# A change to a kernel

A Trainium2 kernel in raw Bass. Each change is traced through the code before it is run; then its result is given, and at the end why.

## The inputs

From the reference program:

~~~python
D_MODEL = 1024
BATCH = 1
SEQ = 2048
DEPTH = 1
GRID_W = 64
CTX_LEN = 256
ROPE_THETA = 10000.0
Q_BLOCK = 128
EPS = 1e-6
MLA_HEADS = 6
MLA_NOPE = 64
MLA_ROPE = 32
MLA_V = 64
MLA_Q_RANK = 256
MLA_KV_RANK = 128
GQA_HEADS = 6
GQA_KV_HEADS = 2
GQA_HEAD_DIM = 64
CONV_WIDTH = 256
D_FF = 4 * D_MODEL
MLA_OUT = MLA_HEADS * MLA_V
GQA_OUT = GQA_HEADS * GQA_HEAD_DIM
MIX_WIDTH = MLA_OUT + GQA_OUT + CONV_WIDTH
GQA_KV_W = GQA_KV_HEADS * GQA_HEAD_DIM
KV_COLS = MLA_KV_RANK + MLA_ROPE + 2 * GQA_KV_W
Q_COLS = MLA_Q_RANK + GQA_HEADS * GQA_HEAD_DIM
IN_COLS = KV_COLS + Q_COLS + 3 * CONV_WIDTH
ALPHA = (2.0 * DEPTH) ** 0.25
BETA = (8.0 * DEPTH) ** -0.25
N_MOD = 6
kernel_name = "hybrid_mla_gqa_shortconv_dit_trunk"
_drawn_inputs = setup_inputs
def setup_inputs(seed: int = 0) -> dict:
    key = jax.random.key(seed)
    ks = jax.random.split(key, 24)
    nrm = jax.random.normal
    f32 = jnp.float32
    d = D_MODEL
    return {
        "x": nrm(ks[0], (BATCH, SEQ, d), f32),
        "c": nrm(ks[1], (BATCH, d), f32),
        "ctx": nrm(ks[2], (BATCH, CTX_LEN, d), f32),
        "c_ctx": nrm(ks[3], (d,), f32),
        "w_ada": nrm(ks[4], (DEPTH, d, N_MOD * d), f32) * (0.5 * d ** -0.5),
        "b_ada": nrm(ks[5], (DEPTH, N_MOD * d), f32) * 0.01,
        "w_in": nrm(ks[6], (DEPTH, d, IN_COLS), f32) * d ** -0.5,
        "g_cq": 1.0 + 0.1 * nrm(ks[7], (DEPTH, MLA_Q_RANK), f32),
        "w_uq": nrm(ks[8], (DEPTH, MLA_Q_RANK, MLA_HEADS * (MLA_NOPE + MLA_ROPE)), f32) * MLA_Q_RANK ** -0.5,
        "g_ckv": 1.0 + 0.1 * nrm(ks[9], (DEPTH, MLA_KV_RANK), f32),
        "w_ukv": nrm(ks[10], (DEPTH, MLA_KV_RANK, MLA_HEADS * (MLA_NOPE + MLA_V)), f32) * MLA_KV_RANK ** -0.5,
        "g_qn": 1.0 + 0.1 * nrm(ks[11], (DEPTH, GQA_HEAD_DIM), f32),
        "g_kn": 1.0 + 0.1 * nrm(ks[12], (DEPTH, GQA_HEAD_DIM), f32),
        "w_conv": nrm(ks[13], (DEPTH, 3, CONV_WIDTH), f32) * 3.0 ** -0.5,
        "w_o": nrm(ks[14], (DEPTH, MIX_WIDTH, d), f32) * (BETA * MIX_WIDTH ** -0.5),
        "ln1_g": 1.0 + 0.1 * nrm(ks[15], (DEPTH, d), f32),
        "ln1_b": 0.02 * nrm(ks[16], (DEPTH, d), f32),
        "w_mlp1": nrm(ks[17], (DEPTH, d, D_FF), f32) * d ** -0.5,
        "w_mlp2": nrm(ks[18], (DEPTH, D_FF, d), f32) * (BETA * D_FF ** -0.5),
        "ln2_g": 1.0 + 0.1 * nrm(ks[19], (DEPTH, d), f32),
        "ln2_b": 0.02 * nrm(ks[20], (DEPTH, d), f32),
    }
def setup_inputs(seed=0):
    import zlib
    import numpy as np
    out = dict(_drawn_inputs(seed))
    spreads = {}
    factors = {'ctx': 8.0,
     'c_ctx': 8.0,
     'b_ada': 6.302,
     'g_cq': 8.0,
     'w_uq': 7.373,
     'g_ckv': 8.0,
     'g_qn': 8.0,
     'g_kn': 8.0,
     'ln1_b': 2.875,
     'ln2_b': 2.957}
    for name, (base, spread) in spreads.items():
        noise = np.random.default_rng([zlib.crc32(name.encode()), seed]).standard_normal(out[name].shape)
        drawn = base * np.exp(spread * noise) if base else spread * noise
        out[name] = __import__('jax').numpy.asarray(drawn.astype(out[name].dtype))
    for name, factor in factors.items():
        out[name] = (out[name] * factor).astype(out[name].dtype)
    return out
~~~

## The kernel

This version passes the check below. Parts that the changes do not touch are left out, as marked.

~~~python
from contextlib import ExitStack
import numpy as np
import concourse.bass as bass
from concourse import mybir
F32 = mybir.dt.float32
F32R = mybir.dt.float32r
ACT = mybir.ActivationFunctionType
ALU = mybir.AluOpType
AX = mybir.AxisListType
P = 128
D = 1024
T = 2048
CTX = 256
KEYS = CTX + T
KD = D // P
TT = T // P
CT = CTX // P
KT = KEYS // P
HM = 6
HG = 6
HKV = 2
DH = 64
NOPE, ROPE = 64, 32
# ... lines 24 to 30 left out
NCOL = O_CC + CW
BANKS = [(0, 416), (416, 384), (800, 512), (1312, 512)]
NORM = NCOL - 3 * CW - O_CKV
QB = 512
# ... lines 35 to 43 left out
def stage_modulate(nc, g, a):
    with ExitStack() as ctx:
        sb = lambda n, s, d=F32: ctx.enter_context(nc.sbuf_tensor(n, s, d))
        sem = lambda n: early_semaphore(nc, g, n)
        SLOTS = 4
# ... lines 49 to 51 left out
        rows = [sb(f"w_in_rows{i}", [P, NCOL]) for i in range(2)]
        en = sb("cond_e", [P, KD * 2])
        row_sb = sb("ada_rows", [2, NM])
        row_ps = ctx.enter_context(nc.psum_tensor("ada_row_ps", [2, NM], F32))
        ps = ctx.enter_context(nc.psum_tensor("ada_ps", [P, 512], F32))
        const_in, e_done, silu_step = sem("m_const_in"), sem("m_e"), sem("m_silu_step")
        w_in = [sem(f"m_w_in{s}") for s in range(SLOTS)]
# ... lines 59 to 61 left out
        w_hi_set, w_lo_set, xt_in = sem("m_w_hi"), sem("m_w_lo"), sem("m_xt_in")
# ... lines 63 to 141 left out
        sb = lambda n, s, d=F32: ctx.enter_context(nc.sbuf_tensor(n, s, d))
        ps = lambda n, s: ctx.enter_context(nc.psum_tensor(n, s, F32))
        sem = lambda n: early_semaphore(nc, g, "p_" + n)
# ... lines 145 to 188 left out
        def schedule(eng, split, work, out, in_halves=False, between=lambda: None):
# ... lines 190 to 448 left out
def stage_expand(nc, g, a):
    with ExitStack() as ctx:
        sb = lambda n, s, d=F32: ctx.enter_context(nc.sbuf_tensor("e_" + n, s, d))
        ps = lambda n, s: ctx.enter_context(nc.psum_tensor("e_" + n, s, F32))
        sem = lambda n: ctx.enter_context(nc.semaphore("e_" + n))
# ... lines 454 to 478 left out
        raw = lambda t: t.bitcast(F32)
# ... lines 480 to 595 left out
        def _(pe):
            pe.wait_ge(ckv_in[0], 32)
            def products(out, parts):
                for q, (sh, sl, mh, ml) in enumerate(parts):
                    for m, (x, y) in enumerate(((sh, mh), (sh, ml), (sl, mh))):
                        mm = nc.tensor.matmul(out, x, y, start=(q == 0 and m == 0), stop=(q == len(parts) - 1 and m == 2))
# ... lines 602 to 621 left out
            for b in range(NQB):
# ... lines 623 to 635 left out
                for t in range(b * VG, (b + 1) * VG) if b < NVG else ():
                    need(pe, v_set, t - 1)
                    k = slice(t * P, (t + 1) * P)
                    products(v_ps[:, t % 2, 0:HM * DH], [(ckv_hi[:, k], ckv_lo[:, k], ukv_hi[:, 384:], ukv_lo[:, 384:])]).then_inc(v_done, 1)
                    maxima(maxima_at(b, "v", t % VG))
            maxima(last_maxima)
BLK = 2 * QB
MAX_CHUNKS = [(k, min(QB, KEYS - k)) for k in range(0, KEYS, QB)]
MAX_ITEMS = [(s, k) for s in range(BLK // P) for k in range(len(MAX_CHUNKS))]
LOADS_G, LOADS_FIRST = 7, 4
def load_first_heads(eng, g, h, done):
    raw = lambda t: t.bitcast(F32)
    kv = h // (HG // HKV)
    rows, krows = slice(h * DH, (h + 1) * DH), slice(kv * DH, (kv + 1) * DH)
    for part in (slice(0, DH), slice(DH, P)):
        eng.dma_start(raw(g.gk_hh[part, :]), g.kg[0][krows]).then_inc(done, 16)
    for half, part in enumerate((slice(0, DH), slice(DH, P))):
        eng.dma_start(raw(g.gq_hl[part, :]), g.qg[half][rows]).then_inc(done, 16)
def load_heads(eng, g, h, done):
    raw = lambda t: t.bitcast(F32)
    kv = h // (HG // HKV)
    rows, krows = slice(h * DH, (h + 1) * DH), slice(kv * DH, (kv + 1) * DH)
    eng.dma_start(raw(g.gk_lo[0:DH, :]), g.kg[1][krows]).then_inc(done, 16)
    eng.dma_start(raw(g.gq_hm[0:DH, :]), g.qg[0][rows]).then_inc(done, 16)
    eng.dma_start(g.gv[:, :, :], g.vg[kv]).then_inc(done, 16)
# ... lines 661 to 669 stand in the diff
        PER_HEAD = 2 * NBLK
        NSB = HM * PER_HEAD
        BATCH = 6
        NBATCH = KT // BATCH
        NPF = 10
        DVE_STEPS = (9, 10, 11, 15, 16, 17)
        POOL_STEPS = (0, 1, 2, 3, 4, 5, 6, 7, 8, 12, 13, 14)
        NDA, NPA = len(DVE_STEPS) - 1, len(POOL_STEPS)
# ... lines 678 to 683 stand in the diff
        v = [sb("v0", [P, KT, DH]), g.gv]
        pf = [sb(f"pf{i}", [P, BLK]) for i in range(NPF)]
# ... lines 686 to 704 stand in the diff
        NI = len(ITEMS)
        QUOTA, AHEAD = (36, 36, 44, 44), 14
        upto = [NI]
        for b in range(NSB):
            upto.append(min(upto[-1] + QUOTA[b % PER_HEAD] + (AHEAD if b == 0 else 0), NI * NSB))
        done_by = lambda b, kt: upto[b] + (upto[b + 1] - upto[b]) * min(kt, KT - 1) // (KT - 1)
        items_of = lambda b, kt: range(done_by(b, kt), done_by(b, kt + 1))
# ... lines 712 to 717 stand in the diff
        mx_done, mx_read, col_set, row_done, row_set = (sem(n) for n in ("mx_done", "mx_read", "col_set", "row_done", "row_set"))
        added_d, added_p, acc_set = sem("added_d"), sem("added_p"), sem("acc_set")
        o_copied, den_done, rden_set, nrm_set, o_hi_set, o_lo_set, o_stored = (sem(n) for n in (
            "o_copied", "den_done", "rden_set", "nrm_set", "o_hi_set", "o_lo_set", "o_stored"))
        wa_in = sem("wa_in")
        cv_in = [sem(f"cv_in{i}") for i in range(2)]
        cv_step, cv_set, cv_stored = sem("cv_step"), sem("cv_set"), sem("cv_stored")
        ada_done, ada_set = sem("ada_done"), sem("ada_set")
        block = ctx.enter_context(nc.Block())
        raw = lambda t: t.bitcast(F32)
# ... lines 728 to 731 left out
        def _(sp):
            sp.dma_start(raw(mk_hi[NOPE:QK, :]), g.kpe[0]).then_inc(in_mh, 16)
            sp.dma_start(raw(mk_lo[NOPE:QK, :]), g.kpe[1]).then_inc(in_mh, 16)
            def load_m(h):
                rows = slice(h * NOPE, (h + 1) * NOPE)
                for part, (k, q, done) in enumerate(((mk_hi, mq_hi, in_mh), (mk_lo, mq_lo, in_ml))):
                    sp.dma_start(raw(k[0:NOPE, :]), g.kn[part][rows]).then_inc(done, 16)
                    sp.dma_start(raw(q[0:NOPE, :]), g.qn[part][rows]).then_inc(done, 16)
                    for r in range(2):
                        sp.dma_start(raw(q[NOPE + 16 * r:NOPE + 16 * (r + 1), :]), g.qr[part][r][h * 16:(h + 1) * 16]).then_inc(done, 16)
                sp.dma_start(v[0][:, :, :], g.vm[h]).then_inc(in_mv, 16)
            def load_wa(i):
                col = (M0 + MT * i) * P
                sp.dma_start(wa[:, :, :], a["w_ada"][:, col:col + MT * P].rearrange("(k p) c -> p k c", p=P)).then_inc(wa_in, 16)
            def load_part(n):
                (c, q), s = PARTS[n], n % 2
                first, last = q * CQ - 1, (q + 1) * CQ + 1
# ... lines 749 to 753 left out
            def store_part(n):
                c, q = PARTS[n]
                sp.wait_ge(cv_set, n + 1)
                for part, t in enumerate((c_hi, c_lo)):
                    tiles = slice(q * CQ // P, (q + 1) * CQ // P)
                    sp.dma_start(g.mix[part][tiles, :, 6 + c, :].rearrange("s p t -> p s t"), by_tile(raw(t[:, :]))).then_inc(cv_stored, 16)
            def store(b):
                h = head_of(b) + (0 if is_mla(b) else HM)
                row = slice((h % 2) * DH, (h % 2 + 1) * DH)
                sp.wait_ge(o_lo_set, b + 1)
                for part, t in enumerate((o_hi, o_lo)):
                    for half in range(2):
                        cols = cols_of(b, half)
                        tiles = slice(cols.start // P, cols.stop // P)
                        sp.dma_start(g.mix[part][tiles, row, h // 2, :].rearrange("s p t -> p s t"), by_tile(raw(t[half * DH:(half + 1) * DH, :]))).then_inc(o_stored, 16)
# ... lines 769 to 772 left out
            for b in range(NSB):
                i = head_of(b)
                if b % PER_HEAD == 0 and i:
                    sp.wait_ge(pv_done, NBATCH * b)
                    load_m(i)
                if b % PER_HEAD == NBLK and i + 1 < HM:
                    sp.wait_ge(pv_done, NBATCH * b)
                    load_first_heads(sp, g, i + 1, in_g)
                    load_heads(sp, g, i + 1, in_g)
                if b:
                    store(b - 1)
                if b - 1 in MOD_BLOCKS[:-1]:
                    n = MOD_BLOCKS.index(b - 1)
                    sp.wait_ge(ada_done, 2 * n + 1)
                    load_wa(n + 1)
                if b and part_in(b - 1) is not None:
                    n = part_in(b - 1)
                    store_part(n)
                    if n + 2 < len(PARTS):
# ... lines 792 to 802 stand in the diff
                return added_d, b * NDA + max(steps_of(b, DVE_STEPS, kt) - 1, 1)
            return added_p, b * NPA + max(steps_of(b, POOL_STEPS, kt) - 1, 1)
        @block.gpsimd
        def _(pool):
            nc.gpsimd.memset(cp[0][:, 0:1], 0.0).then_inc(cv_step, 1)
# ... lines 808 to 811 left out
            def conv(n, k):
                (c, q), s = PARTS[n], n % 2
                tap = lambda j: g.gcol[:, 3 + 3 * c + j:4 + 3 * c + j].to_broadcast([P, CQ])
# ... lines 815 to 839 left out
            for b in range(NSB):
                acc, n, part = acc_p[b % 2], 0, part_in(b)
                for j, kt in enumerate(POOL_STEPS):
                    if j == 0:
                        continue
                    pool.wait_ge(exped, b * KT + kt + 1)
# ... lines 846 to 852 left out
                    nc.gpsimd.tensor_tensor(acc[:, :], left[:, :], pf[(b * KT + kt) % NPF][:, :], ALU.add).then_inc(added_p, 1)
# ... lines 854 to 860 left out
        def _(act):
            def row(b):
                for r in range(2):
                    act.wait_ge(row_done, 2 * b + r + 1)
                    if is_mla(b):
                        nc.scalar.activation(mq_hi[QK:QK + 1, cols_of(b, r)], mx[r][QK:QK + 1, :], ACT.Copy).then_inc(row_set, 1)
                    else:
                        nc.scalar.activation(gq_hm[DH:DH + 1, cols_of(b, r)], mx[r][DH:DH + 1, :], ACT.Copy).then_inc(row_set, 1)
            def copy_o(b):
                act.wait_ge(pv_done, NBATCH * (b + 1))
                need(act, nrm_set, b)
                nc.scalar.activation(o_sb[:, :], o_ps[:, :], ACT.Copy).then_inc(o_copied, 1)
            def high(b):
                act.wait_ge(nrm_set, b + 1)
# ... lines 875 to 880 stand in the diff
                    n = b * KT + kt
                    act.wait_ge(scored, n + 1)
                    if n >= NPF:
                        act.wait_ge(pv_done, (n - NPF) // BATCH + 1)
                        act.wait_ge(*den_added(*divmod(n - NPF, KT)))
# ... lines 886 to 891 stand in the diff
            high(NSB - 1)
        @block.vector
        def _(dve):
            nc.vector.memset(raw(mcol[1][:, :, :]), 0.0).then_inc(consts, 1)
# ... lines 896 to 907 left out
            def den_add(b, kt):
# ... lines 909 to 912 left out
                dve.wait_ge(exped, b * KT + kt + 1)
# ... lines 914 to 920 left out
                nc.vector.tensor_tensor(acc[:, :], left[:, :], pf[(b * KT + kt) % NPF][:, :], ALU.add).then_inc(added_d, 1)
# ... lines 922 to 929 left out
            def low(b):
                dve.wait_ge(o_hi_set, b + 1)
                need(dve, o_stored, 64 * b)
                nc.vector.tensor_tensor(o_lo[:, :], o_nrm[:, :], o_hi[:, :], ALU.subtract).then_inc(o_lo_set, 1)
            columns(0)
            nc.vector.memset(raw(mcol[0][:, :, :]), 0.0)
            nc.vector.memset(raw(mk_hi[QK:QK + 1, :]), 1.0).then_inc(consts, 1)
            dve.wait_ge(consts, 2)
            for b in range(NSB):
                for kt in range(KT):
# ... lines 940 to 942 left out
                            columns(b + 1)
                    if kt == BATCH - 1 and b:
# ... lines 945 to 950 stand in the diff
                    if b in MOD_BLOCKS:
                        i = MOD_BLOCKS.index(b)
                    if b in MOD_BLOCKS and kt == ADA_COPY:
                        dve.wait_ge(ada_done, 2 * i + 1)
                        nc.vector.tensor_copy(ada_row[:, :], t_ps[:, :]).then_inc(ada_set, 1)
                    if b in MOD_BLOCKS and kt == ADA_ADD:
                        dve.wait_ge(ada_done, 2 * i + 2)
                        m = slice(M0 + i * MT, M0 + (i + 1) * MT)
                        nc.vector.tensor_tensor(g.mods[:, m, :], t_ps[:, 0:2 * MT].rearrange("p (m c) -> p m c", c=2),
                                                g.b_ada[:, m, None].to_broadcast([P, MT, 2]), ALU.add).then_inc(ada_set, 1)
            normalise(NSB - 1)
            low(NSB - 1)
            dve.wait_ge(ada_set, 2 * len(MOD_BLOCKS))
            nc.vector.tensor_scalar(g.mods[:, 32:40, :], g.mods[:, 32:40, :], 1.0, None, ALU.add).then_inc(ada_set, 1)
        @block.tensor
        def _(pe):
            def item(c):
# ... lines 968 to 970 left out
                for row in range(NSB):
                    if c in (upto[row], upto[row] + 1):
                        pe.wait_ge(row_set, 2 * row + c % 2 + 1)
# ... lines 974 to 978 left out
                first = (b % NBLK) * BLK + s * P
# ... lines 980 to 982 left out
            def lay_row(b):
                pe.wait_ge(col_set, b + 1)
                need(pe, mx_read, upto[b] - NI)
                for r in range(2):
                    for s in range(4):
                        mm = nc.tensor.matmul(mx[r][:, s * P:(s + 1) * P], mcol[0 if is_mla(b) else 1][:, 4 * r + s], g.minus_ident_r[:, :],
                                              start=True, stop=True)
                    mm.then_inc(row_done, 1)
            def scores(b, kt, half, beside):
# ... lines 992 to 1004 left out
                for m, (x, y) in enumerate(ops):
                    mm = nc.tensor.matmul(out, x, y, start=(m == 0), stop=(m == len(ops) - 1))
# ... lines 1007 to 1012 left out
            def values(b, kt):
# ... lines 1014 to 1019 left out
                for half in range(2):
                    mm = nc.tensor.matmul(o_ps[half * DH:(half + 1) * DH, :], v[0 if is_mla(b) else 1][:, kt], pf[n % NPF][:, half * QB:(half + 1) * QB],
# ... lines 1022 to 1024 left out
            def denominators(b):
                pe.wait_ge(added_p, NPA * (b + 1))
                need(pe, nrm_set, b)
                pe.wait_ge(ada_set, 2 * sum(1 for m in MOD_BLOCKS if m <= b))
                for half in range(2):
                    mm = nc.tensor.matmul(t_ps[half * DH:(half + 1) * DH, :], g.ones[:, 0:DH], acc_p[b % 2][:, half * QB:(half + 1) * QB],
                                          start=True, stop=True, skip_group_check=True)
                mm.then_inc(den_done, 1)
            def modulations(i):
                pe.wait_ge(wa_in, 16 * (i + 1))
                need(pe, nrm_set, MOD_BLOCKS[i])
                for k in range(KD):
                    mm = ada_strip(nc, g, t_ps, wa, k)
                mm.then_inc(ada_done, 1)
            def modulation_columns(i):
                pe.wait_ge(ada_set, 2 * i + 1)
                for c in range(MT):
                    mm = nc.tensor.matmul(t_ps[:, 2 * c:2 * c + 2], ada_row[:, c * P:(c + 1) * P], g.sel[:, :], start=True, stop=True)
                mm.then_inc(ada_done, 1)
            lay_row(0)
            for b in range(NSB):
                i = MOD_BLOCKS.index(b) if b in MOD_BLOCKS else None
                for kt in range(KT):
                    for half in range(2):
                        scores(b, kt, half, items_of(b, kt))
                    if i is not None and kt == ADA_TURN:
                        modulation_columns(i)
                    if kt == KT - 1 and b + 1 < NSB:
                        lay_row(b + 1)
                    if kt % BATCH == BATCH - 1:
                        if kt == BATCH - 1 and b:
                            denominators(b - 1)
                        for s in range(kt - BATCH + 1, kt + 1):
# ... lines 1058 to 1064 stand in the diff
                              start=True, stop=True)
    return mm
ORDER = (3, 5, 2, 4, 1, 7, 6)
LEFT = {1: ("11", "22", 1), 2: ("21", "22", 1), 3: ("11", None, 0), 4: ("22", None, 0), 5: ("11", "12", 1), 6: ("21", "11", -1), 7: ("12", "22", -1)}
RIGHT = {1: ("11", "22", 1), 2: ("11", None, 0), 3: ("12", "22", -1), 4: ("21", "11", -1), 5: ("22", None, 0), 6: ("11", "12", 1), 7: ("21", "22", 1)}
NP = len(ORDER)
SLOTS = 8
DIRECT = 3
SUMS = {side: [pos for pos, i in enumerate(ORDER) if table[i][1]] for side, table in (("left", LEFT), ("right", RIGHT))}
def slot_of(j):
    return (4 + j) % SLOTS
def plus(sign):
    return ALU.add if sign > 0 else ALU.subtract
def right_parts(u, i):
    quarter = {"11": u[0][:, 0:4], "21": u[0][:, 4:8], "12": u[1][:, 0:4], "22": u[1][:, 4:8]}
    first, second, sign = RIGHT[i]
    return quarter[first], quarter.get(second), sign
# ... lines 1082 to 1087 left out
def stage_mix(nc, g, a):
    with ExitStack() as ctx:
        sb = lambda n, s, d=F32: ctx.enter_context(nc.sbuf_tensor("o_" + n, s, d))
        ps = lambda n, s: ctx.enter_context(nc.psum_tensor("o_" + n, s, F32))
# ... lines 1092 to 1104 stand in the diff
        RING, SUM_RING = 3, 2
        ring_hi, ring_lo = ([sb(f"ring_{n}{e}", [P, 512], F32R)[:, :] for e in range(RING)] for n in ("hi", "lo"))
# ... lines 1107 to 1120 stand in the diff
        x1_stored = [sem(f"x1_stored{i}") for i in range(2)]
        uc_stored = [sem(f"uc_stored{e}") for e in range(RING)]
# ... lines 1123 to 1129 stand in the diff
                return None if pos < DIRECT else p * (NP - DIRECT) + pos - DIRECT
            return 4 * (NP - DIRECT) + (p - 4) * NP + pos
        def target(p, pos):
            use, j = ring_use(p, pos), p % 4
            if use is None:
                return by_tile(g.slot_hi[slot_of(pos)][:, j, :]), by_tile(g.slot_lo[slot_of(pos)][:, j, :])
            return by_tile(ring_hi[use % RING]), by_tile(ring_lo[use % RING])
        def target_free(eng, p, pos):
            use = ring_use(p, pos)
            if use is not None:
                need(eng, uc_stored[use % RING], 32 * (use // RING))
        sums_before = lambda p, pos: len(SUMS["right"]) * p + SUMS["right"].index(pos)
# ... lines 1142 to 1165 stand in the diff
                for pos in range(NP):
                    use = ring_use(p, pos)
                    if use is None:
                        continue
                    sp.wait_ge(lo_set, NP * p + pos + 1)
                    for part, at in enumerate((ring_hi, ring_lo)):
# ... lines 1172 to 1178 stand in the diff
                sp.dma_start(g.x1[t * P:(t + 1) * P, :], x1[s % 2]).then_inc(x1_stored[s % 2], 16)
            sp.wait_ge(cols_in, 16)
            sp.wait_ge(mlp_in, 32)
# ... lines 1182 to 1184 left out
            for i in range(2):
                sp.wait_ge(x1_stored[i], 16 * (TT // 2))
        @block.scalar
        def _(act):
            def load_x(s):
                t = TILE[s]
                if s >= 2:
                    act.wait_ge(y_read, s - 1)
# ... lines 1193 to 1201 stand in the diff
                need(act, lo_set, NP * (s // 2))
                for k in range(KD):
# ... lines 1204 to 1206 left out
            def highs(p):
                for pos, i in enumerate(ORDER):
                    first, second, sign = right_parts(u, i)
                    hi, lo = target(p, pos)
                    target_free(act, p, pos)
                    if second is None:
                        act.wait_ge(u_set, 2 * p + 2)
                    else:
                        act.wait_ge(sum_set, sums_before(p, pos) + 1)
                        first = total[sums_before(p, pos) % SUM_RING]
                    nc.scalar.activation(hi, first, ACT.Copy).then_inc(hi_set, 1)
            for s in range(TT):
                if s:
                    stream(s - 1)
                act.wait_ge(var_set, s + 1)
                nc.scalar.activation(rstd[:, :], var[:, :], ACT.Sqrt, scale=-2.0).then_inc(std_set, 1)
                if s + 2 < TT:
# ... lines 1224 to 1226 left out
            stream(TT - 1)
        @block.vector
        def _(dve):
            dve.wait_ge(cols_in, 16)
            nc.vector.tensor_tensor(u_cols[:, 0:KD], ln_cols[:, 0:KD], g.mods[:, 32:40, 0], ALU.mult)
# ... lines 1232 to 1240 stand in the diff
            def work(s):
                seen, at = [0], r[s % 2]
# ... lines 1243 to 1246 left out
                dve.wait_ge(y_done, s + 1)
# ... lines 1248 to 1252 left out
                nc.vector.scalar_tensor_tensor(out=at, in0=x[s % 2], scalar=ALPHA, in1=at, op0=ALU.mult, op1=ALU.add).then_inc(y_read, 1)
                dve.wait_ge(y_read, s + 1)
# ... lines 1255 to 1264 left out
                nc.vector.tensor_scalar(at, at, mv[:, 0:1], rstd[:, 0:1], ALU.subtract, ALU.mult).then_inc(normed, 1)
# ... lines 1266 to 1273 left out
            def lows(p):
                for pos, i in enumerate(ORDER):
                    first, second, sign = right_parts(u, i)
# ... lines 1277 to 1279 left out
                    if second is not None:
                        first = total[sums_before(p, pos) % SUM_RING]
                    nc.vector.tensor_tensor(lo, first, hi, ALU.subtract).then_inc(lo_set, 1)
# ... lines 1283 to 1287 left out
        def _(pool):
            def sums(p):
                for pos in SUMS["right"]:
                    first, second, sign = right_parts(u, ORDER[pos])
# ... lines 1292 to 1295 left out
                    nc.gpsimd.tensor_tensor(total[k % SUM_RING], first, second, plus(sign)).then_inc(sum_set, 1)
            pool.wait_ge(rows_in, 32)
            for s in range(TT):
                if s and (s - 1) % 2:
                    sums((s - 1) // 2)
        @block.tensor
# ... lines 1302 to 1316 stand in the diff
                pe.wait_ge(gate_step, 2)
                need(pe, u_set, s)
# ... lines 1319 to 1330 stand in the diff
        raw = lambda t: t.bitcast(F32)
        flat = lambda t: t.rearrange("p c n -> p (c n)")
        sb = lambda n, s, d=F32: ctx.enter_context(nc.sbuf_tensor("f_" + n, s, d))
        slot_hi, slot_lo = g.slot_hi, g.slot_lo
        work, small = sb("work", [P, 12, 512]), g.cond_pad[:, :, :].rearrange("p k c -> p (k c)")[:, 0:144]
        with nc.sbuf_tensor("f_wx", [P, 2 * NP, 512], F32R) as wx:
# ... lines 1337 to 1340 left out
        bank = ps("bank", [P, 8, 512])
# ... lines 1342 to 1353 left out
        PRODS = [(hf, i) for hf in range(2) for i in ORDER2]
        CH = NQ // 2
# ... lines 1356 to 1413 left out
        LAST = len(PRODS) - 1
# ... lines 1415 to 1833 left out
        def _(pool):
# ... lines 1835 to 1855 left out
            def tail(n, pos):
                if n or pos not in SUMS["right"]:
                    return
                first, second, sign = right_parts(tail_u, ORDER[pos])
# ... lines 1860 to 1871 left out
        def _(pe):
            for n in range(PAIRS):
                hf, q = divmod(n, NQ)
                for pos in range(NP):
# ... lines 1876 to 1887 left out
                    for k in range(4):
                        for j, (w, x) in enumerate(((left, slot_hi), (left, slot_lo), (left_lo, slot_hi))):
                            mm = nc.tensor.matmul(by_pair(bank[:, m % 8, :]), w[:, k], x[s][:, :, k * P:(k + 1) * P], start=(k == 0 and j == 0), stop=(k == 3 and j == 2))
# ... lines 1891 to 1893 left out
            def two(pr, tt, s, f, start, stop):
                tok = slice(tt * P, (tt + 1) * P)
                for j, (x, y) in enumerate(((slot_hi, slot_hi), (slot_hi, slot_lo), (slot_lo, slot_hi))):
                    mm = nc.tensor.matmul(bank[:, 4 * (pr % 2) + tt, :], x[s][:, f, tok], y[s][:, 2 + f, :], start=(start and j == 0), stop=(stop and j == 2))
                return mm
            for pr in range(LAST):
# ... lines 1900 to 1904 left out
                for c in range(CH):
                    cc = pr * CH + c
                    pe.wait_ge(clo, 2 * cc + 2)
                    for f in range(2):
                        for tt in range(4):
# ... lines 1910 to 1916 left out
                            mm = two(pr, tt, chunk_slot(cc), f, c == 0 and f == 0, c == CH - 1 and f == 1)
# ... lines 1918 to 1929 left out
            for tt in range(4):
                for c in range(TOGETHER, CH):
                    cc = LAST * CH + c
                    pe.wait_ge(clo, 2 * cc + 2)
                    for f in range(2):
                        mm = two(LAST, tt, chunk_slot(cc), f, False, c == CH - 1 and f == 1)
                mm.then_inc(tt_done, 1)
def make_shared(nc, ctx, a):
    g = Shared()
    g.early = []
    sb = lambda n, s, d=F32: ctx.enter_context(nc.sbuf_tensor(n, s, d))
# ... lines 1941 to 1947 left out
    g.low = sb("low", [P, 4096], F32R)
# ... lines 1949 to 1958 left out
    g.qn, g.qr = dram("s_qn", [2, HM * NOPE, T]), dram("s_qr", [2, 2, HM * 16, T])
    g.kn = dram("s_kn", [2, HM * NOPE, KEYS])
    g.vm = dram("s_vm", [HM, P, KT, DH])
    g.mix = dram("s_mix", [2, TT, P, KD, P])
# ... lines 1963 to 1965 left out
    return g
STAGES = [stage_modulate, stage_project, stage_expand, stage_attend, stage_mix, stage_mlp]
# ... lines 1968 to 1973 stand in the diff
        for stage in stages or STAGES:
            if stage is stage_expand:
                w_in.close()
# ... lines 1977 to 1993 stand in the diff
    row, col = (t // 64).astype(np.float32), (t % 64).astype(np.float32)
    out = []
    for dim in (DH, ROPE):
        n = dim // 4
        inv = (np.float32(10000.0) ** (-np.arange(n, dtype=np.float32) / np.float32(n))).astype(np.float32)
        ang = np.concatenate([row[:, None] * inv, col[:, None] * inv], axis=-1)
        out += [np.cos(ang).astype(np.float32), np.sin(ang).astype(np.float32)]
    return out
def lay_out(x, c, ctx, c_ctx, w_ada, b_ada, w_in, g_cq, w_uq, g_ckv, w_ukv, g_qn, g_kn,
            w_conv, w_o, ln1_g, ln1_b, w_mlp1, w_mlp2, ln2_g, ln2_b):
    f = lambda t: np.ascontiguousarray(t)
    tiles = lambda t: f(t.reshape(-1, P, KD, P).transpose(0, 3, 2, 1))
# ... lines 2006 to 2041 left out
~~~

## The check

Each version is built for the chip and then run in the instruction-level simulator with its race detector on. The run must end, and the outputs must be finite and agree with the reference within bounds. A version can fail by a data race, a semaphore race, a deadlock, NaN or inf, wrong values, a read of memory that it has not written, or a refusal by the build. The simulator fills memory that was never written with NaN and refuses most reads of bytes that still belong to an earlier tile.

## Change 1, to the kernel above

~~~diff
--- before.py
+++ after.py
@@ -661,9 +661,39 @@
 def ada_strip(nc, g, out, w, k):
     strip = slice(32 * (k % 4), 32 * (k % 4) + 32)
     return nc.tensor.matmul(out[strip, :], g.cond_pad[:, k], w[:, k, :], start=(k < 4), stop=(k >= KD - 4), skip_group_check=True)
+def open_slots(nc, g):
+    g.heads.close()
+    sb = lambda n, s, d: g.ctx.enter_context(nc.sbuf_tensor(n, s, d))
+    front = sb("slots", [P, 14, 4, 512], F32R)
+    first, second = (g.low[:, 2048 * n:2048 * (n + 1)].rearrange("p (j n) -> p j n", j=4) for n in range(2))
+    f = [front[:, n] for n in range(14)]
+    g.slot_hi = f[0:4] + [first, f[9], f[10], f[8]]
+    g.slot_lo = f[4:8] + [f[11], f[12], f[13], second]
+    g.u = sb("stream", [P, 4, 512], F32)
+    flat = lambda t: t.rearrange("p c n -> p (c n)")
+    g.wo_hi, g.wo_lo = ([flat(t[k // 2][:, 2 * (k % 2):2 * (k % 2) + 2, :]) for k in range(KD)] for t in (g.slot_hi, g.slot_lo))
+    tiles = lambda t: t.rearrange("p c (k t) -> p (c k) t", t=P)
+    g.m_hi = [tiles(g.slot_hi[7][:, 2 * i:2 * i + 2, :]) for i in range(2)]
+    g.m_lo = [tiles(g.slot_lo[7][:, 2 * (1 - i):2 * (1 - i) + 2, :]) for i in range(2)]
+    sem = lambda n: g.ctx.enter_context(nc.semaphore("o_" + n))
+    g.w_in = [sem(f"w_in{i}") for i in range(len(g.rows))]
+    g.w_hi_set, g.w_lo_set, g.y_done = sem("w_hi_set"), sem("w_lo_set"), sem("y_done")
+    g.mix_in = [sem(f"mix_in{i}") for i in range(2)]
+def load_mix(eng, g, s):
+    for part, m in enumerate((g.m_hi, g.m_lo)):
+        eng.dma_start(m[s % 2].bitcast(F32), g.mix[part][MIX_TILES[s]]).then_inc(g.mix_in[s % 2], 16)
+def mix_row(nc, pe, g, y, s, k):
+    for n, (x_, w_) in enumerate(((g.m_hi, g.wo_hi), (g.m_hi, g.wo_lo), (g.m_lo, g.wo_hi))):
+        for half in range(2):
+            mm = nc.tensor.matmul(y[:, half, :], x_[s % 2][:, k], w_[k][:, half * 512:(half + 1) * 512],
+                                  start=(k == 0 and n == 0), stop=(k == KD - 1 and n == 2))
+    return mm
+MIX_TILES = [hf * 8 + half * 4 + j for hf in range(2) for j in range(4) for half in range(2)]
 def stage_attend(nc, g, a):
     with ExitStack() as ctx:
-        sb = lambda n, s, d=F32: ctx.enter_context(nc.sbuf_tensor("a_" + n, s, d))
+        mem = ctx.enter_context(ExitStack())
+        g.y = [g.banks.enter_context(nc.psum_tensor(f"o_y{i}", [P, 2, 512], F32)) for i in range(2)]
+        sb = lambda n, s, d=F32: mem.enter_context(nc.sbuf_tensor("a_" + n, s, d))
         ps = lambda n, s: ctx.enter_context(nc.psum_tensor("a_" + n, s, F32))
         sem = lambda n: ctx.enter_context(nc.semaphore("a_" + n))
         NBLK = T // BLK
@@ -678,6 +708,13 @@
         head_of = lambda b: b // PER_HEAD
         is_mla = lambda b: b % PER_HEAD >= NBLK
         cols_of = lambda b, half: slice((b % NBLK) * BLK + half * QB, (b % NBLK) * BLK + (half + 1) * QB)
+        M0, MT = 16, 4
+        MOD_BLOCKS = (0, 2, 4, 6, 8, 12, 16, 20)
+        wa, ada_row = sb("wa", [P, KD, MT * P]), sb("ada_row", [P, MT * P])
+        CQ = 512
+        cp = [sb(f"cp{i}", [P, CQ + 2]) for i in range(2)]
+        cb = [sb(f"cb{i}", [P, CQ]) for i in range(2)]
+        cy, ct = sb("cy", [P, CQ]), sb("ct", [P, CQ])
         mk_hi, mk_lo = sb("mk_hi", [QK + 1, KEYS], F32R), sb("mk_lo", [QK, KEYS], F32R)
         mq_hi, mq_lo = sb("mq_hi", [QK + 1, T], F32R), sb("mq_lo", [QK, T], F32R)
         gk_hh, gk_lo, gq_hl, gq_hm = g.gk_hh, g.gk_lo, g.gq_hl, g.gq_hm
@@ -686,19 +723,12 @@
         acc_d = [sb(f"acc_d{i}", [P, BLK]) for i in range(2)]
         acc_p = [sb(f"acc_p{i}", [P, BLK]) for i in range(2)]
         o_sb, o_nrm = sb("o_sb", [P, QB]), sb("o_nrm", [P, QB])
-        o_hi, o_lo = g.low[:, 2048:2560], g.low[:, 2560:3072]
+        o_hi, o_lo = sb("o_hi", [P, QB], F32R), sb("o_lo", [P, QB], F32R)
         QT = BLK // P
         mpart = g.mpart
         mcol = [by_tile(g.low[:, 0:1024]), by_tile(g.low[:, 1024:2048])]
-        M0, MT = 16, 4
-        MOD_BLOCKS = (0, 2, 4, 6, 8, 12, 16, 20)
-        wa, ada_row = sb("wa", [P, KD, MT * P]), sb("ada_row", [P, MT * P])
-        CQ = 512
-        cp = [sb(f"cp{i}", [P, CQ + 2]) for i in range(2)]
-        cb = [sb(f"cb{i}", [P, CQ]) for i in range(2)]
-        cy, ct = sb("cy", [P, CQ]), sb("ct", [P, CQ])
         c_hi, c_lo = g.low[:, 3072:3584], g.low[:, 3584:4096]
-        sc = [ps(f"sc{i}", [P, BLK]) for i in range(2)]
+        sc = [t[:, :, :].rearrange("p b n -> p (b n)") for t in g.y]
         mx = [ps(f"mx{i}", [P, QB]) for i in range(2)]
         o_ps, t_ps = ps("o", [P, QB]), ps("t", [P, QB])
         CHUNKS, ITEMS = MAX_CHUNKS, MAX_ITEMS
@@ -712,6 +742,10 @@
         PARTS = [(c, q) for c in range(CW // P) for q in range(T // CQ)]
         part_in = lambda b: head_of(b) * NBLK + b % NBLK if is_mla(b) and head_of(b) * NBLK < len(PARTS) else None
         ADA_BATCH, ADA_COPY, ADA_TURN, ADA_ADD = 11, 12, 14, 15
+        mem.close()
+        open_slots(nc, g)
+        W_BLOCK, W_HIGHS, W_LOWS = NSB - 1, {3: 0, 4: 1, 6: 2, 7: 3, 13: 4, 14: 5, 15: 6, 16: 7}, {7: 0, 8: 1, 9: 2, 10: 3, 13: 4, 14: 5, 15: 6, 16: 7}
+        DEN_AT = 2
         consts = sem("consts")
         in_mh, in_ml, in_mv, in_g = sem("in_mh"), sem("in_ml"), sem("in_mv"), sem("in_g")
         scored, exped, pv_done = sem("scored"), sem("exped"), sem("pv_done")
@@ -792,11 +826,19 @@
                         load_part(n + 2)
                 if b == NSB - 2:
                     for k, row in enumerate(g.rows):
-                        sp.dma_start(row, a["w_o"][k * P:(k + 1) * P, :]).then_inc(in_g, 16)
+                        sp.dma_start(row, a["w_o"][k * P:(k + 1) * P, :]).then_inc(g.w_in[k], 16)
+            for k in range(len(g.rows), KD):
+                sp.wait_ge(g.w_lo_set, k - len(g.rows) + 1)
+                sp.dma_start(g.rows[k % len(g.rows)], a["w_o"][k * P:(k + 1) * P, :]).then_inc(g.w_in[k % len(g.rows)], 16)
+            sp.wait_ge(o_stored, 64 * (NSB - 1))
+            sp.wait_ge(cv_stored, 32 * len(PARTS))
+            load_mix(sp, g, 0)
+            sp.wait_ge(scored, NSB * KT)
+            load_mix(sp, g, 1)
             store(NSB - 1)
             sp.wait_ge(o_stored, 64 * NSB)
             sp.wait_ge(cv_stored, 32 * len(PARTS))
-            sp.wait_ge(in_g, 16 * (LOADS_G * (HM - 1) + len(g.rows)))
+            sp.wait_ge(in_g, 16 * LOADS_G * (HM - 1))
         steps_of = lambda b, steps, kt: sum(1 for s in steps if s <= kt)
         def den_added(b, kt):
             if kt in DVE_STEPS:
@@ -875,6 +917,11 @@
                 need(act, o_lo_set, b)
                 need(act, o_stored, 64 * b)
                 nc.scalar.activation(o_hi[:, :], o_nrm[:, :], ACT.Copy).then_inc(o_hi_set, 1)
+            def weight_high(k):
+                act.wait_ge(pv_done, NBATCH * (NSB - 2))
+                act.wait_ge(cv_set, len(PARTS))
+                act.wait_ge(g.w_in[k % len(g.rows)], 16 * (k // len(g.rows) + 1))
+                nc.scalar.activation(g.wo_hi[k], g.rows[k % len(g.rows)], ACT.Copy).then_inc(g.w_hi_set, 1)
             row(0)
             for b in range(NSB):
                 for kt in range(KT):
@@ -886,6 +933,8 @@
                     nc.scalar.activation(pf[n % NPF][:, :], sc[n % 2][:, :], ACT.Exp, scale=SCALES[0 if is_mla(b) else 1]).then_inc(exped, 1)
                     if kt == BATCH - 1 and b:
                         high(b - 1)
+                    if b == W_BLOCK and kt in W_HIGHS:
+                        weight_high(W_HIGHS[kt])
                 if b + 1 < NSB:
                     row(b + 1)
                 copy_o(b)
@@ -945,6 +994,10 @@
                         normalise(b - 1)
                     if kt == BATCH and b:
                         low(b - 1)
+                    if b == W_BLOCK and kt in W_LOWS:
+                        k = W_LOWS[kt]
+                        dve.wait_ge(g.w_hi_set, k + 1)
+                        nc.vector.tensor_tensor(g.wo_lo[k], g.rows[k % len(g.rows)], g.wo_hi[k], ALU.subtract).then_inc(g.w_lo_set, 1)
                     if kt in (11, 17):
                         for s in (kt - 2, kt - 1, kt):
                             den_add(b, s)
@@ -1058,7 +1111,14 @@
                             values(b, s)
                         if i is not None and kt == ADA_BATCH:
                             modulations(i)
-            denominators(NSB - 1)
+            pe.wait_ge(g.mix_in[0], 32)
+            pe.wait_ge(exped, NSB * KT)
+            for k in range(KD):
+                pe.wait_ge(g.w_lo_set, k + 1)
+                mm = mix_row(nc, pe, g, g.y[0], 0, k)
+                if k == DEN_AT:
+                    denominators(NSB - 1)
+            mm.then_inc(g.y_done, 1)
 def gate_row(nc, pe, g, ps_pair, m0):
     for k in range(KD):
         mm = nc.tensor.matmul(ps_pair[:, k * P:(k + 1) * P], g.mods[:, m0 + k, 0:1].to_broadcast([P, P]), g.ident[:, :],
@@ -1092,13 +1152,6 @@
         sem = lambda n: ctx.enter_context(nc.semaphore("o_" + n))
         raw = lambda t: t.bitcast(F32)
         flat = lambda t: t.rearrange("p c n -> p (c n)")
-        stage = g.rows
-        N = len(stage)
-        wo_hi = [flat(g.slot_hi[k // 2][:, 2 * (k % 2):2 * (k % 2) + 2, :]) for k in range(KD)]
-        wo_lo = [flat(g.slot_lo[k // 2][:, 2 * (k % 2):2 * (k % 2) + 2, :]) for k in range(KD)]
-        tiles = lambda t: t.rearrange("p c (k t) -> p (c k) t", t=P)
-        m_hi = [tiles(g.slot_hi[7][:, 2 * i:2 * i + 2, :]) for i in range(2)]
-        m_lo = [tiles(g.slot_lo[7][:, 2 * i:2 * i + 2, :]) for i in range(2)]
         x, r, x1 = ([sb(f"{n}{i}", [P, D])[:, :] for i in range(2)] for n in ("x", "r", "x1"))
         gate, ln_g, ln_b = (sb(n, [P, D])[:, :] for n in ("gate", "ln_g", "ln_b"))
         u = stream_tiles(g)
@@ -1107,14 +1160,11 @@
         total = [by_tile(sb(f"total{e}", [P, 512])[:, :]) for e in range(SUM_RING)]
         ln_cols, u_cols = sb("ln_cols", [P, 2 * KD]), sb("u_cols", [P, 2 * KD])
         stats, mv, var, rstd, tmp = sb("stats", [P, 2, 6]), sb("mv", [P, 2]), sb("var", [P, 1]), sb("rstd", [P, 1]), sb("tmp", [P, 1])
+        y = g.y
         t_x = ps("t_x", [P, 2, 512])
-        y = [ps(f"y{i}", [P, 2, 512]) for i in range(2)]
         rows_in, cols_in, gate_step, cols_set = sem("rows_in"), sem("cols_in"), sem("gate_step"), sem("cols_set")
-        w_in = [sem(f"w_in{i}") for i in range(N)]
-        w_hi_set, w_lo_set = sem("w_hi_set"), sem("w_lo_set")
-        mix_in = [sem(f"mix_in{i}") for i in range(2)]
         x_in = [sem(f"x_in{i}") for i in range(2)]
-        y_done, y_read = sem("y_done"), sem("y_read")
+        y_done, y_read = g.y_done, sem("y_read")
         step, var_set, std_set, normed, scaled, x1_set = (sem(n) for n in ("step", "var_set", "std_set", "normed", "scaled", "x1_set"))
         x_turned, u_set = sem("x_turned"), sem("u_set")
         sum_set, hi_set, lo_set = sem("sum_set"), sem("hi_set"), sem("lo_set")
@@ -1123,7 +1173,7 @@
         mlp_in = sem("mlp_in")
         block = ctx.enter_context(nc.Block())
         STEPS = 6
-        TILE = [hf * 8 + half * 4 + j for hf in range(2) for j in range(4) for half in range(2)]
+        TILE = MIX_TILES
         PAIRS = len(TILE) // 2 - 1
         def ring_use(p, pos):
             if p < 4:
@@ -1142,24 +1192,9 @@
         summed_lows = lambda k: NP * (k // len(SUMS["right"])) + SUMS["right"][k % len(SUMS["right"])] + 1
         @block.sync
         def _(sp):
-            def load_m(s):
-                t = TILE[s]
-                if s >= 2:
-                    sp.wait_ge(y_done, s - 1)
-                for part, m in enumerate((m_hi, m_lo)):
-                    sp.dma_start(raw(m[s % 2]), g.mix[part][t]).then_inc(mix_in[s % 2], 16)
-            load_m(0)
             sp.dma_start(ln_cols[:, :], a["ln1_cols"]).then_inc(cols_in, 16)
-            load_m(1)
-            for k in range(KD):
-                if k >= N:
-                    sp.wait_ge(w_lo_set, k - N + 1)
-                    sp.dma_start(stage[k % N], a["w_o"][k * P:(k + 1) * P, :]).then_inc(w_in[k % N], 16)
-                else:
-                    sp.sem_inc(w_in[k], 16)
             for row, name in ((ln_g, "ln1_g"), (ln_b, "ln1_b")):
                 sp.dma_start(row, a[name]).then_inc(rows_in, 16)
-            sp.wait_ge(w_lo_set, KD)
             for q in range(2):
                 sp.dma_start(g.raw[:, q], a["w1"][q]).then_inc(mlp_in, 16)
             def store_sums(p):
@@ -1172,7 +1207,8 @@
                         sp.dma_start(g.uc[p // 4, pos, part][:, p % 4, :], raw(at[use % RING])).then_inc(uc_stored[use % RING], 16)
             for s, t in enumerate(TILE):
                 if s + 2 < TT:
-                    load_m(s + 2)
+                    sp.wait_ge(y_done, s + 1)
+                    load_mix(sp, g, s + 2)
                 if s and s % 2 == 0:
                     store_sums(s // 2 - 1)
                 sp.wait_ge(x1_set, s + 1)
@@ -1193,9 +1229,6 @@
                 act.dma_start(x[s % 2], a["x"][t * P:(t + 1) * P, :]).then_inc(x_in[s % 2], 16)
             load_x(0)
             load_x(1)
-            for k in range(KD):
-                act.wait_ge(w_in[k % N], 16 * (k // N + 1))
-                nc.scalar.activation(wo_hi[k], stage[k % N], ACT.Copy).then_inc(w_hi_set, 1)
             act.wait_ge(cols_set, 2)
             def stream(s):
                 act.wait_ge(x_turned, s + 1)
@@ -1232,9 +1265,6 @@
             nc.vector.tensor_tensor(u_cols[:, KD:2 * KD], ln_cols[:, KD:2 * KD], g.mods[:, 32:40, 0], ALU.mult).then_inc(cols_set, 1)
             dve.wait_ge(cols_set, 1)
             nc.vector.tensor_tensor(u_cols[:, KD:2 * KD], u_cols[:, KD:2 * KD], g.mods[:, 24:32, 0], ALU.add).then_inc(cols_set, 1)
-            for k in range(KD):
-                dve.wait_ge(w_hi_set, k + 1)
-                nc.vector.tensor_tensor(wo_lo[k], stage[k % N], wo_hi[k], ALU.subtract).then_inc(w_lo_set, 1)
             dve.wait_ge(gate_step, 1)
             nc.vector.tensor_copy(gate, t_x[:, :, :].rearrange("p b n -> p (b n)")).then_inc(gate_step, 1)
             dve.wait_ge(gate_step, 2)
@@ -1302,15 +1332,10 @@
         def _(pe):
             gate_row(nc, pe, g, t_x[:, :, :].rearrange("p b n -> p (b n)"), 16).then_inc(gate_step, 1)
             def work(s):
-                pe.wait_ge(mix_in[s % 2], 32 * (s // 2 + 1))
+                pe.wait_ge(g.mix_in[s % 2], 32 * (s // 2 + 1))
                 need(pe, y_read, s - 1)
                 for k in range(KD):
-                    if s == 0:
-                        pe.wait_ge(w_lo_set, k + 1)
-                    for n, (x_, w_) in enumerate(((m_hi, wo_hi), (m_hi, wo_lo), (m_lo, wo_hi))):
-                        for half in range(2):
-                            mm = nc.tensor.matmul(y[s % 2][:, half, :], x_[s % 2][:, k], w_[k][:, half * 512:(half + 1) * 512],
-                                                  start=(k == 0 and n == 0), stop=(k == KD - 1 and n == 2))
+                    mm = mix_row(nc, pe, g, y[s % 2], s, k)
                 mm.then_inc(y_done, 1)
             def turn(s):
                 pe.wait_ge(normed, s + 1)
@@ -1319,12 +1344,12 @@
                 for k in range(KD):
                     mm = nc.tensor.transpose(t_x[:, k // 4, (k % 4) * P:(k % 4 + 1) * P], r[s % 2][:, k * P:(k + 1) * P], g.ident[:, :])
                 mm.then_inc(x_turned, 1)
-            for s in range(TT):
+            for s in range(1, TT):
                 work(s)
-                if s:
-                    turn(s - 1)
+                turn(s - 1)
             turn(TT - 1)
 def stage_mlp(nc, g, a):
+    g.banks.close()
     with ExitStack() as ctx:
         ps = lambda n, s: ctx.enter_context(nc.psum_tensor("f_" + n, s, F32))
         sem = lambda n: ctx.enter_context(nc.semaphore("f_" + n))
@@ -1968,6 +1993,7 @@
 def build(nc, a, stages=None):
     with ExitStack() as ctx:
         g = make_shared(nc, ctx, a)
+        g.ctx, g.banks = ctx, ctx.enter_context(ExitStack())
         w_in = ctx.enter_context(ExitStack())
         g.w_hi, g.w_lo = (w_in.enter_context(nc.sbuf_tensor(f"win_{part}", [P, KD, NCOL], F32R)) for part in ("hi", "lo"))
         g.xt = [w_in.enter_context(nc.sbuf_tensor(f"xt{i}", [P, KD, P], F32)) for i in range(2)]
@@ -1977,17 +2003,10 @@
                 g.raw_rows = ctx.enter_context(nc.sbuf_tensor("raw_rows", [P, 4, D], F32))
                 g.rows = [g.raw_rows[:, i, :] for i in range(4)]
                 g.raw = g.raw_rows[:, :, :].rearrange("p (q r) n -> p q (r n)", q=2).rearrange("p q (k f) -> p q k f", k=KD)
-                heads = ctx.enter_context(ExitStack())
-                sb = lambda n, s, d=F32R: heads.enter_context(nc.sbuf_tensor("h_" + n, s, d))
+                g.heads = ctx.enter_context(ExitStack())
+                sb = lambda n, s, d=F32R: g.heads.enter_context(nc.sbuf_tensor("h_" + n, s, d))
                 g.gk_hh, g.gk_lo, g.gq_hl, g.gq_hm = sb("gk_hh", [P, KEYS]), sb("gk_lo", [DH + 1, KEYS]), sb("gq_hl", [P, T]), sb("gq_hm", [DH + 1, T])
                 g.gv, g.mpart = sb("gv", [P, KT, DH], F32), [sb(f"mpart{i}", [P, BLK // P, len(MAX_CHUNKS)], F32) for i in range(2)]
-            if stage is stage_mix:
-                heads.close()
-                sb = lambda n, s, d=F32R: ctx.enter_context(nc.sbuf_tensor(n, s, d))
-                high, low = sb("slot_hi", [P, SLOTS - 2, 4, 512]), sb("slot_lo", [P, SLOTS, 4, 512])
-                g.slot_hi = [g.low[:, 2048 * n:2048 * (n + 1)].rearrange("p (j n) -> p j n", j=4) for n in range(2)] + [high[:, n] for n in range(SLOTS - 2)]
-                g.slot_lo = [low[:, n] for n in range(SLOTS)]
-                g.u = sb("stream", [P, 4, 512], F32)
             stage(nc, g, a)
 def rope_tables():
     t = np.arange(T)
~~~

### Trace

1. Hunks in order.
- New helpers: `open_slots` (14 slots of 8192 B, `stream`, `wo_*`, `m_*`, semaphores `w_in`, `w_hi_set`, `w_lo_set`, `y_done`, `mix_in`), `load_mix`, `mix_row`, `MIX_TILES`. Attend gets a `mem` stack, and `g.y` in PSUM.
- `wa`, `ada_row`, `cp`, `cb`, `cy`, `ct` are allocated earlier; `o_hi`, `o_lo` leave `g.low`; `sc` becomes a view of `g.y`.
- `mem.close()`, `open_slots`, the W tables.
- SP: `w_o` rows on `g.w_in`, two `load_mix` calls, the `in_g` total.
- ACT `weight_high`; DVE weight lows; PE tile 0 of the mix around `denominators(NSB - 1)`.
- stage_mix: names, weight loops and waits removed, tile 0 skipped; stage_mlp closes `g.banks`; build keeps `g.heads`.

2. Address map, padding left out, in bytes from the start of the heads. gk_hh 0, gk_lo 9216, gq_hl 18432, gq_hm 26624, gv 34816, mpart 39424, wa 39744, ada_row 56128, cp 58176, cb 62288, cy 66384, ct 68432, mk_hi 70480, mk_lo 79696, mq_hi 88912, mq_lo 97104, v0 105296, pf 109904, acc_d 150864, acc_p 159056, o_sb and o_nrm 167248, o_hi and o_lo 171344, end 175440. The slots start at 0 if the freed space is reused. `wo_hi[k]` is 4096k, `wo_lo[k]` is 32768 + 4096k, `m_hi[0]` is 65536 to 69632, `m_hi[1]` is 69632 to 73728. `m_lo[0]` is `g.low[3072:4096]`, `m_lo[1]` is `g.low[2048:3072]`.

3. Does it fit? The mix stage needs 122880 for slots and stream, 24576 for x, r, x1, 12288 for gate and the ln rows, 12288 for rings, 4096 for totals and 196 small, so 176324. The old mix stage had the same sum on the same base, and it was built. Attend's 175440, even with some padding of `cp`, is below that. PSUM: 2 + 2 banks for `g.y`, two for mx, one each for o and t: eight. Mix has 4 + 2; `g.banks.close()` precedes the 8-bank tensor of mlp. Space closes.

4. Does ACT overwrite live GQA heads? BLK is 1024, NBLK 2, PER_HEAD 4, NSB 24; `is_mla` holds for b % 4 in 2, 3, so the last GQA block is 21. `act.wait_ge(pv_done, NBATCH * (NSB - 2))` is 66 = 3 × 22, so values of blocks 0 to 21 are finished. Matmuls complete in program order, as the Trainium skill's TensorE page states, so the earlier scores and maxima of those blocks are finished too. The last head load is issued at b = 18. Closed for `wo_hi`.

5. `wo_lo` lies on gq_hm's tail, gv, mpart, wa, ada_row, cp and cb. DVE waits `w_hi_set`, which carries ACT's waits. wa and ada_row are last read by PE in block 20, covered by 66. cp and cb belong to conv; ACT also waits `cv_set` for 8 parts, the last in block 15. mpart: upto[22] = 926, upto[23] = min(970, 960) = 960 and upto[24] = 960, so block 23 has no maxima; `columns(23)` runs in block 22, and its `col_set` reaches DVE through PE's `lay_row(23)`, ACT's `row(23)` and `w_hi_set`. Nothing live is hit.

6. Weight ring of four rows. SP loads k = 0..3 at b = 22. ACT does highs 0..3 at kt 3, 4, 6, 7; DVE lows at 7, 8, 9, 10. After its loop SP waits `w_lo_set` 1..4 and loads k = 4..7 on the same four semaphores; ACT waits 32 at kt 13..16, lows follow at 13..16. Could this lock? SP must first finish `store(22)`, which needs `low(22)` at DVE kt 6, which precedes low 0 at kt 7. While ACT waits for the second rows, from kt 13 on, PE needs ACT's exps only, and they resume when the rows arrive. Each second load is issued after the first was consumed, so no wait counts a foreign increment.

7. `load_mix(0)`: SP waits `o_stored` 64 × 23 and `cv_stored` 256. Tile 0 covers tokens 0 to 127; block 23 has b % 2 = 1, tokens 1024 to 2047, tiles 8 to 15. Every store into tile 0 belongs to block 22 or earlier, or to conv. `MIX_TILES` begins 0, 4, so `load_mix(1)` is also below tile 8. The later `store(23)` touches neither. Target bytes: cb's tail, cy, ct and c_hi/c_lo are finished with the stored parts.

8. `load_mix(1)` writes ct's tail and mk_hi. `sp.wait_ge(scored, NSB * KT)` is 432, every score of the last block; the exp that uses the same count reads both halves. `g.low[2048:3072]` was o_hi/o_lo, now moved to own tensors, so `store(23)` reads other bytes. Closed.

9. PSUM alias: `mix_row` writes `g.y[0]`, which is sc[0]. PE waits `exped` 432, so ACT's last reads are over. `start` falls on k == 0, n == 0 in each half's own bank. `denominators(23)` inside the chain writes t_ps, another bank, so no open group is cleared.

10. Does the interleaving lock? At k == 2 PE needs `w_lo_set` 3 only, `mix_in[0]` 32 and `exped` 432, and inside `denominators(23)` `added_p` 288, `nrm_set` 23 and `ada_set` 16, none of which depends on the `den_done` that `denominators(23)` itself raises. `normalise(23)`, `low(23)` and SP's `store(23)` follow. k = 3..7 need lows that DVE issues before its `normalise(23)`. SP's `load_mix(1)` needs scores, not denominators. No cycle.

11. Mix stage. `y_done` is already 1 from attend; DVE's wait s + 1 and SP's `wait_ge(y_done, s + 1)` before `load_mix(s + 2)` match: s = 0 fills m[0] after tile 0, s = 13 loads 15. PE starts at 1, waits `mix_in[1]` 32, then 64 for s = 2. `turn(0)` follows `work(1)` as before. The removed `w_lo_set` wait guarded `g.raw` over the rows; SP already waited `o_lo_set` 24 in `store(23)`, after DVE's last low. Direct slots 4, 5, 6 are low[0:2048], f9, f10 and f11 to f13, apart from the weights (0..3) and m (7).

12. Operands: ACT Copy and DVE subtract work on [P, 1024] SBUF at partition 0, matmul shapes are the old ones. `in_g` loses only the row loads it used to count. Tensors used after their handle is freed: the `f_wx` block, closed before later use of its stage, suggests the same pattern; the deciding lines are left out.

13. Nothing found breaks an order or a value. The riskiest new access is the mix load of tile 0 and the weights over live heads; `sp.wait_ge(o_stored, 64 * (NSB - 1))` and the `pv_done` wait of 66 close them. The forecast is a pass, with left-out conv and score lines as the remaining doubt.

Verdict before the run: it passes the check (chance of passing: 82 in 100).

### Result

The version passed the check. It also gave the right result on a Trainium2 chip.

## Why change 1 passed

A near version read memory that it had not written, or went out of bounds:

~~~text
RuntimeError: Attempt to read data for psum tensor o_y0 (id: 18) accessed memory that's potentially conflicting with
  - a_sc0 (line 696, 
~~~

From that version to this one:

~~~diff
--- before.py
+++ after.py
@@ -693,4 +693,5 @@
     with ExitStack() as ctx:
         mem = ctx.enter_context(ExitStack())
+        g.y = [g.banks.enter_context(nc.psum_tensor(f"o_y{i}", [P, 2, 512], F32)) for i in range(2)]
         sb = lambda n, s, d=F32: mem.enter_context(nc.sbuf_tensor("a_" + n, s, d))
         ps = lambda n, s: ctx.enter_context(nc.psum_tensor("a_" + n, s, F32))
@@ -728,5 +729,5 @@
         mcol = [by_tile(g.low[:, 0:1024]), by_tile(g.low[:, 1024:2048])]
         c_hi, c_lo = g.low[:, 3072:3584], g.low[:, 3584:4096]
-        sc = [ps(f"sc{i}", [P, BLK]) for i in range(2)]
+        sc = [t[:, :, :].rearrange("p b n -> p (b n)") for t in g.y]
         mx = [ps(f"mx{i}", [P, QB]) for i in range(2)]
         o_ps, t_ps = ps("o", [P, QB]), ps("t", [P, QB])
@@ -745,5 +746,4 @@
         open_slots(nc, g)
         W_BLOCK, W_HIGHS, W_LOWS = NSB - 1, {3: 0, 4: 1, 6: 2, 7: 3, 13: 4, 14: 5, 15: 6, 16: 7}, {7: 0, 8: 1, 9: 2, 10: 3, 13: 4, 14: 5, 15: 6, 16: 7}
-        y0 = sc[0][:, :].rearrange("p (b n) -> p b n", b=2)
         DEN_AT = 2
         consts = sem("consts")
@@ -1116,5 +1116,5 @@
             for k in range(KD):
                 pe.wait_ge(g.w_lo_set, k + 1)
-                mm = mix_row(nc, pe, g, y0, 0, k)
+                mm = mix_row(nc, pe, g, g.y[0], 0, k)
                 if k == DEN_AT:
                     denominators(NSB - 1)
@@ -1161,5 +1161,5 @@
         ln_cols, u_cols = sb("ln_cols", [P, 2 * KD]), sb("u_cols", [P, 2 * KD])
         stats, mv, var, rstd, tmp = sb("stats", [P, 2, 6]), sb("mv", [P, 2]), sb("var", [P, 1]), sb("rstd", [P, 1]), sb("tmp", [P, 1])
-        y = [ps(f"y{i}", [P, 2, 512]) for i in range(2)]
+        y = g.y
         t_x = ps("t_x", [P, 2, 512])
         rows_in, cols_in, gate_step, cols_set = sem("rows_in"), sem("cols_in"), sem("gate_step"), sem("cols_set")
@@ -1350,4 +1350,5 @@
             turn(TT - 1)
 def stage_mlp(nc, g, a):
+    g.banks.close()
     with ExitStack() as ctx:
         ps = lambda n, s: ctx.enter_context(nc.psum_tensor("f_" + n, s, F32))
@@ -1993,5 +1994,5 @@
     with ExitStack() as ctx:
         g = make_shared(nc, ctx, a)
-        g.ctx = ctx
+        g.ctx, g.banks = ctx, ctx.enter_context(ExitStack())
         w_in = ctx.enter_context(ExitStack())
         g.w_hi, g.w_lo = (w_in.enter_context(nc.sbuf_tensor(f"win_{part}", [P, KD, NCOL], F32R)) for part in ("hi", "lo"))
~~~

The change makes PE compute mix tile 0 in stage_attend and DVE read it in stage_mix. The result must survive a stage boundary under one tensor.

Here `g.y` is allocated once on `g.banks`. `sc` is a rearranged view of it, PE writes `mix_row(nc, pe, g, g.y[0], 0, k)`, and stage_mix takes `y = g.y`. Writer and reader name the same tensor.

The near version wrote through `y0 = sc[0][:, :].rearrange(...)`, a view of `a_sc0`, and stage_mix made a new `o_y0` with `y = [ps(f"y{i}", [P, 2, 512]) for i in range(2)]`. PE no longer writes tile 0 there, so the first read of `o_y0` met bytes last written as `a_sc0`. The message names both tensors. The deciding rule comes from the message and the description of the check: most reads under one tensor's name of bytes last written under another's are refused. That the read is DVE's work on tile 0 is likely; the message does not name the instruction. How the near version would behave on the chip was not run.

Reuse as scores is closed by `pe.wait_ge(exped, NSB * KT)`, 432, since ACT reads both `sc` buffers before it. The SBUF risk is closed by `act.wait_ge(pv_done, NBATCH * (NSB - 2))`, 66, and `sp.wait_ge(scored, NSB * KT)`, for the conv buffers by the waits on `cv_set` and `cv_stored`, and for mpart by the chain from `col_set` through `lay_row(23)` and `row(23)` to `w_hi_set`.

The trace in hindsight. The forecast was right. Steps 4 to 8 decided it for SBUF and step 9 for the PSUM hazard: the waits of 66, 432, 1472 (64 × 23) and 256 recount correctly, as do the addresses of step 2, padding left out, and the 176324 bytes of step 3.

Step 9 noted that `g.y[0]` is `sc[0]`, yet never asked under which name stage_mix reads tile 0, which is what the near run failed on; `y = g.y` went unexamined there. Step 12 rested on a guess about `f_wx` from left-out lines. Step 5's placement of `columns(23)` also rests partly on left-out lines. The pass settles the doubts about the conv and score lines for these runs.

To carry over. When work moves to an earlier stage and its result stays in PSUM, check that the later reader uses the same allocated tensor, not a new one that merely lands on the same banks.
